# A change to a kernel

A Trainium2 kernel in raw Bass. Each change is traced through the code before it is run; then its result is given, and at the end why.

## The inputs

From the reference program:

~~~python
D_MODEL = 1024
BATCH = 1
SEQ = 256
DEPTH = 2
N_A = DEPTH // 2
N_B = DEPTH - N_A
CONV_WIDTH = 31
FFN_CONV_WIDTH = 3
D_FF = 2816
N_HEADS = 8
HEAD_DIM = D_MODEL // N_HEADS
WINDOWS = (128, 512, 2048)
DILATIONS = (1, 4, 16)
N_GROUPS = len(WINDOWS)
Q_WIDTH = N_GROUPS * N_HEADS * HEAD_DIM
BLOCK = 128
EPS = 1e-6
NEG_INF = -1e30
DEPTH_2 = 1
GRID_W = 64
CTX_LEN = 256
NH_M = 4
DQK_M = D_MODEL // 8
DV_M = D_MODEL // 4
MLSTM_CHUNK = 128
NH_D = 8
DH_D = D_MODEL // 16
Q_BLOCK = 128
ROPE_BASE = 10000.0
N_EXPERTS = 32
TOP_K = 4
D_FF_2 = D_MODEL
SWIGLU_LIMIT = 7.0
SWIGLU_ALPHA = 1.702
EXPERT_BLOCK = 128
NORM_EPS = 1e-6
SPLIT_SIZES = (NH_M * DQK_M, NH_M * DQK_M, NH_M * DV_M, 4 * NH_M, NH_M * DV_M,
               NH_D * 2 * DH_D, NH_D * 2 * DH_D, NH_D * 2 * DH_D, D_MODEL, D_MODEL)
IN_COLS = sum(SPLIT_SIZES)
_drawn_inputs = setup_inputs
def setup_inputs(seed=0):
    out = dict(first_inputs(seed))
    for name, value in second_inputs(seed + 1).items():
        if name != "x":
            out[name + "_2"] = value
    return out
def setup_inputs(seed=0):
    import zlib
    import numpy as np
    out = dict(_drawn_inputs(seed))
    spreads = {}
    factors = {'ffn_post_g': 3.363,
     'cm_b_in': 4.267,
     'cm_ln_b': 4.022,
     'kv_norm_g': 3.891,
     'ffn_dw_b': 4.194,
     'ctx_2': 2.962,
     'ada_b_2': 4.351,
     'norm1_g_2': 8.0,
     'norm2_g_2': 8.0,
     'mlstm_gate_b_2': 2.883,
     'mlstm_norm_g_2': 121.211,
     'diff_lambda_2': 8.0,
     'diff_norm_g_2': 40.819,
     'router_b_2': 36.247,
     'exp_b1_2': 38.282,
     'exp_b2_2': 200.0,
     'final_norm_g_2': 26.968}
    for name, (base, spread) in spreads.items():
        noise = np.random.default_rng([zlib.crc32(name.encode()), seed]).standard_normal(out[name].shape)
        drawn = base * np.exp(spread * noise) if base else spread * noise
        out[name] = jnp.asarray(drawn.astype(out[name].dtype))
    for name, factor in factors.items():
        out[name] = (out[name] * factor).astype(out[name].dtype)
    return out
~~~

## The kernel

This version passes the check below. Parts that the changes do not touch are left out, as marked.

~~~python
from contextlib import ExitStack
import numpy as np
import concourse.bass as bass
from concourse import mybir
P = 128
T = 256
D = 1024
KT = D // P
D_FF = 2816
FT = D_FF // P
TAPS = 31
GROUPS = 3
HEADS = 8
EXPERTS = 32
TOP_K = 4
CAP = 64
# ... lines 17 to 23 stand in the diff
UNIT_BANKS = 3
STAT = 3
WORK = 4
EPS = 1e-6
# ... lines 28 to 36 left out
AX = mybir.AxisListType
# ... lines 38 to 47 left out
FIRST_UNIT, SLABS_OF, UNITS_OF = {}, {}, {}
LOADS = []
_u = 0
for _n, _k, _w in SCHEDULE:
    FIRST_UNIT[_n], SLABS_OF[_n], UNITS_OF[_n] = _u, _k, _w
# ... lines 53 to 61 left out
SLAB_AT = {_at: _g for _g, _at in enumerate(LOADS)}
DENSE_SLABS, UNITS = len(LOADS), _u
# ... lines 64 to 127 left out
class Steps:
    def __init__(self, eng, sem):
        self.eng, self.sem, self.n, self.base = eng, sem, 0, 0
    def do(self, ins):
        self.n += 1
        ins.then_inc(self.sem, 1)
        return self.n
    def ended(self, upto=None):
        self.eng.wait_ge(self.sem, self.base + (self.n if upto is None else upto))
    def __call__(self, ins):
        self.do(ins)
        self.ended()
def build(nc, d_x, d_ctx, d_par, d_con, d_mmask, d_rows, d_gatew, d_routerw, d_b1, d_b2, d_cond, d_dense, d_experts, d_out):
    ctx = ExitStack()
    with ctx:
        sems = {}
        norms = ["n0", "ln", "n1", "n2", "n3", "n4", "n6", "n7", "n8", "nc", "n9"]
# ... lines 145 to 151 stand in the diff
            for i, s in enumerate(stages):
                shared[f"{s}_{kind}"] = (f"{kind}_from_{stages[0]}_on", i * count)
        def before(name):
            return shared.get(name, (name, 0))[1]
        def sem(name):
            name = shared.get(name, (name, 0))[0]
            if name not in sems:
                sems[name] = ctx.enter_context(nc.semaphore(name))
            return sems[name]
# ... lines 161 to 163 left out
        spare = sb("spare", 3 * SLAB)
        X = sb("X", KT * T)[:, :].rearrange("p (c t) -> p c t", c=KT)
# ... lines 166 to 169 left out
        arena = sb("arena", arena_n)
        small = sb("small", 512)
        banks = [ctx.enter_context(nc.psum_tensor(f"bank{i}", [P, 512], F32)) for i in range(8)]
        def C(name, n=128, at=0):
            return con[:, CON[name] + at:CON[name] + at + n]
        def par_col(name, i):
            return par[:, PAR[name] + i:PAR[name] + i + 1]
        def area(at, n):
            assert at + n <= arena_n, (at, n)
            return arena[:, at:at + n]
        def tiles(ap, c):
            return ap.rearrange("p (c t) -> p c t", c=c)
        ident, ones = C("ident"), C("ones")
        H = tiles(area(0, 2048), KT)
        SQ = tiles(area(2048, 2048), KT)
        RS = area(4096, 512)
        TMP = area(4608, 1024)
        NB = 5632
        PADW = TAPS - 1 + T
        G = tiles(area(NB, KT * PADW), KT)
# ... lines 190 to 207 left out
        UC = tiles(area(NB, 2048), KT)
# ... lines 209 to 227 left out
        DPT = tiles(area(NB, 1024), 4)
        GO, GA, SQM = (tiles(spare[:, SLAB * i:SLAB * (i + 1)], KT) for i in range(3))
        GB = tiles(area(NB + 6144, 2048), KT)
        YM = tiles(area(NB + 11264, 2048), KT)
# ... lines 232 to 258 stand in the diff
        EPS_COL = small[:, 120:121]
        EPS_D = small[:, 96:97]
        ONE_COL = small[:, 122:123]
        GS1 = tiles(small[:, 128:144], 8)
        GS2 = small[:, 144:152]
        LAM = small[:, 152:160]
# ... lines 265 to 279 stand in the diff
            eng.wait_ge(sem(f"unit{u % UNIT_BANKS}"), u // UNIT_BANKS + 1)
        def unit_half(eng, u, halves):
            eng.wait_ge(sem(f"read{u % UNIT_BANKS}"), 2 * (u // UNIT_BANKS) + halves)
        def read_sem(u):
# ... lines 284 to 287 left out
        def units_read(eng, name):
            last = FIRST_UNIT[name] + UNITS_OF[name]
            for u in range(last - UNIT_BANKS, last):
                unit_half(eng, u, 2)
# ... lines 292 to 295 left out
        def slab_used(eng, g):
            name, i = LOADS[g]
            if name == "ada":
                eng.wait_ge(sem("ada_done"), ada_products(i + 1))
            elif name == "gb":
                eng.wait_ge(sem("gb_done"), 2 * i + 2)
            elif UNITS_OF[name]:
                unit_ready(eng, FIRST_UNIT[name] + ((i + 1) * UNITS_OF[name] - 1) // SLABS_OF[name])
            else:
                eng.wait_ge(sem(name + "_slab"), before(name + "_slab") + i + 1)
        def extra_passes(eng):
# ... lines 307 to 319 stand in the diff
        for i in range(2):
            second.append((FIRST_UNIT["mq"] + i, [MQ[:, 2 * i + j, :] for j in range(2)]))
        for name, to in (("mk", MK), ("mv", MV), ("dq", DQ), ("dk", DK), ("dv", DV)):
# ... lines 323 to 336 left out
        def acc(c):
            return banks[WORK + c // 2][:, (c % 2) * T:(c % 2 + 1) * T]
        block = ctx.enter_context(nc.Block())
        @block.sync
        def _(sp):
            sp.dma_start(X, d_x).then_inc(sem("x_in"), 16)
# ... lines 343 to 348 stand in the diff
                    sp.dma_start(rows[:, :], d_rows).then_inc(sem("rows_in"), 16)
                    sp.dma_start(GW, d_gatew).then_inc(sem("gatew_in"), 16)
                if g == RING - 1:
                    sp.dma_start(CSR, tiles(d_cond, 2)).then_inc(sem("cond_in"), 16)
                if g == SLAB_AT["mq", 1]:
                    sp.wait_ge(sem("ffn1_out_slab"), before("ffn1_out_slab") + 11)
                    sp.dma_start(CT, d_ctx).then_inc(sem("ctx_in"), 16)
# ... lines 356 to 365 stand in the diff
            def expert_used(n, j):
                if j < 16:
# ... lines 368 to 396 stand in the diff
                w = slab(g).rearrange("p (k n) -> p k n", k=KT)
                slab_loaded(pe, g)
                if u >= UNIT_BANKS:
# ... lines 400 to 458 left out
            def attention():
                def scores(h):
                    if h:
                        pe.wait_ge(sem("att_masked"), 4 * h)
                    for qt, keys, ats in ((1, 256, (0, 256, 512)), (0, 128, (768, 896, 1024))):
                        for g in range(GROUPS):
                            at = ats[g]
# ... lines 466 to 585 left out
            for h in range(4):
# ... lines 587 to 609 left out
                for v in range(2):
                    for kt in range(4):
                        at = h * T + v * P
# ... lines 613 to 653 left out
                    pe.wait_ge(sem("d_out"), h)
# ... lines 655 to 658 left out
            def do_stat(first, end):
                for h in range(first, end):
                    pe.wait_ge(sem("do_sq"), before("do_sq") + h + 1)
# ... lines 662 to 665 left out
            pe.wait_ge(sem("d_out"), HEADS)
            stage("wa", HM, "a_out", count=1)
            do_stat(6, 8)
            stage("wa", HM, first=1, count=3)
# ... lines 670 to 709 stand in the diff
                    for c in range(4 * b, 4 * b + 4):
                        for t in range(2):
                            ins = nc.tensor.matmul(banks[4 + b][:, (c % 4) * P:(c % 4 + 1) * P], U2T[:, t, c * P:(c + 1) * P],
                                                   SEL[:, t, :], start=(t == 0), stop=(t == 1))
                    ins.then_inc(sem("gathered"), 1)
            def scatter(n):
                pe.wait_ge(sem("ye"), n * 2 + 1)
                pe.wait_ge(sem("sgt"), n + 1)
                for j in range(4):
                    pe.wait_ge(sem("scat_read"), n * 4 + (j + 1))
                    for c in (2 * j, 2 * j + 1):
# ... lines 721 to 742 stand in the diff
            def hidden(n):
                for c in range(4):
                    pe.wait_ge(sem("act"), n * 4 + (c + 3))
                    for j in range(2):
                        ins = nc.tensor.transpose(banks[6 + c // 2][:, (c % 2 * 2 + j) * P:(c % 2 * 2 + j + 1) * P],
# ... lines 748 to 789 stand in the diff
            scatter(n_end)
            pe.wait_ge(sem("scat_read"), n_end * 4 + 6)
            stat("n11", 0, mean)
        @block.scalar
        def _(act):
            def square(name, src, ready=None, sq=SQ):
                for c in range(KT):
                    if ready:
                        act.wait_ge(sem(ready), before(ready) + c + 1)
                    nc.scalar.activation(sq[:, c, :], src(c), ACT.Square).then_inc(sem(name + "_sq"), 1)
            def root(name, half):
                if before(name + "_root"):
                    act.wait_ge(sem(name + "_root"), before(name + "_root"))
                nc.scalar.activation(small[:, 121:122], EPS_COL, ACT.Sqrt)
                act.wait_ge(sem(name + "_sum"), before(name + "_sum") + 1)
                nc.scalar.activation(RS[:, half * T:(half + 1) * T], banks[STAT][:, half * T:(half + 1) * T],
                                     ACT.Sqrt, bias=EPS_COL).then_inc(sem(name + "_root"), 1)
            def ffn_in(layer):
                name = f"ffn{layer}_in"
                for j in range(FT + 1):
                    if j < FT:
# ... lines 811 to 814 left out
                        for half, buf in ((0, F_CA), (1, F_CG)):
                            c = half * FT + j
                            nc.scalar.activation(buf[:, j % 2, :], half_of(u, half), ACT.Identity,
                                                 bias=par_col("ffn_dw_b", layer * 44 + c),
# ... lines 819 to 824 left out
            def attention():
                def exps(h):
                    S, Pm, sm = A_S[h % 2], A_P[h % 2], A_SM[h % 2]
                    for i, (a, b) in enumerate(((0, 768), (768, 1152))):
# ... lines 829 to 831 left out
                        nc.scalar.activation(Pm[:, a:b], S[:, a:b], ACT.Exp, bias=sm[:, 2 + i:3 + i],
                                             accum_out=sm[:, 4 + i:5 + i]).then_inc(sem("att_exp"), 1)
# ... lines 834 to 851 left out
            for j in range(8):
                u = FIRST_UNIT["cm_in"] + j
                unit_ready(act, u)
                nc.scalar.activation(G[:, j, TAPS - 1:], half_of(u, 0), ACT.Identity,
                                     bias=par_col("cm_b_in", j)).then_inc(read_sem(u), 1)
                nc.scalar.activation(SG[:, j, :], half_of(u, 1), ACT.Sigmoid,
                                     bias=par_col("cm_b_in", 8 + j)).then_inc(read_sem(u), 1)
# ... lines 859 to 870 left out
            for j in range(8):
                u = FIRST_UNIT["cm_out"] + j // 2
                unit_ready(act, u)
                nc.scalar.activation(SQ[:, j, :], half_of(u, j % 2), ACT.Square,
                                     bias=par_col("cm_b_out", j)).then_inc(sem("n1_sq"), 1)
# ... lines 876 to 968 left out
            for h in range(HEADS):
# ... lines 970 to 978 left out
                nc.scalar.copy(DO[:, h, :], banks[2][:, 0:T]).then_inc(sem("d_out"), 1)
                act.wait_ge(sem("d_out"), h + 1)
                nc.scalar.activation(SQD[:, h, :], DO[:, h, :], ACT.Square).then_inc(sem("do_sq"), 1)
# ... lines 982 to 987 left out
            for b in range(4):
                act.wait_ge(sem("do_sum"), 1 if b < 3 else 2)
                nc.scalar.activation(RSD[:, 512 * b:512 * b + 512], banks[4 + b][:, :], ACT.Sqrt, bias=EPS_D,
                                     scale=(1.0 - LAM_INIT) ** -2).then_inc(sem("do_root"), 1)
            gate("ga", GA)
            gate("gb", GB)
            for c in range(KT):
                unit_half(act, FIRST_UNIT["wo"] + c // 2, c % 2 + 1)
# ... lines 996 to 1006 stand in the diff
                for b in range(2):
                    act.wait_ge(sem("gathered"), n * 2 + (b + 1))
                    nc.scalar.copy(XGT[:, 4 * b:4 * b + 4, :], tiles(banks[4 + b][:, :], 4)).then_inc(sem("xgt"), 1)
            def sigmoid(n, c):
# ... lines 1011 to 1017 stand in the diff
                act.wait_ge(sem("scattered"), n * 4 + 4)
                nc.scalar.copy(SGT, banks[4][:, 0:256]).then_inc(sem("sgt"), 1)
                sigmoid(n, 2)
                sigmoid(n, 3)
                spread(n + 1)
                act.wait_ge(sem("down"), n * 4 + 4)
                for b in range(2):
                    act.wait_ge(sem("act_t"), n * 2 + (b + 3))
                    nc.scalar.copy(ACTT[:, 4 * b:4 * b + 4, :], tiles(banks[6 + b][:, :], 4)).then_inc(sem("act_out"), 1)
                act.wait_ge(sem("down"), n * 4 + 8)
                for b in range(2):
# ... lines 1029 to 1036 stand in the diff
            V = nc.vector
            def rstd(name, half):
                dve.wait_ge(sem(name + "_root"), before(name + "_root") + 1)
                r = RS[:, half * T:(half + 1) * T]
# ... lines 1041 to 1112 left out
            def ada(first, end):
                for i in range(first, end):
                    slab_loaded(dve, SLAB_AT["ada", i])
                    w = tiles(slab(SLAB_AT["ada", i]), 2)
                    for j in range(2):
                        for v in range(2 if i < ADA_BOTH else 1):
# ... lines 1119 to 1121 left out
                            V.scalar_tensor_tensor(JUNK[:, n % 3, :], w[:, j, :], 1.0, CSR[:, v, :], ALU.mult, ALU.mult,
                                                   accum_out=MOD[:, 2 * i + j, v:v + 1]).then_inc(sem("ada_done"), 1)
# ... lines 1124 to 1319 left out
                V.tensor_tensor(HM[:, c, :], HM[:, c, :], GO[:, c, :], ALU.mult).then_inc(sem("a_out"), 1)
# ... lines 1321 to 1323 left out
                dve.wait_ge(sem("ga_sig"), c // 2 + 1)
                V.tensor_tensor(YM[:, c, :], GA[:, c, :], half_of(u, c % 2), ALU.mult).then_inc(read_sem(u), 1)
            for b in range(4):
                dve.wait_ge(sem("do_root"), b + 1)
# ... lines 1328 to 1332 left out
            for c in range(KT):
                me.ended(me.n - 3 + c // 2)
                V.scalar_tensor_tensor(DO[:, c, :], DO[:, c, :], par_col("d_norm", c), RSD[:, c * T:(c + 1) * T],
                                       ALU.mult, ALU.mult).then_inc(sem("b_out"), 1)
# ... lines 1337 to 1342 stand in the diff
                unit_ready(dve, u)
                if c >= 4:
                    dve.wait_ge(sem("ym"), c - 3)
                dve.wait_ge(sem("gb_sig"), c // 2 + 1)
                V.tensor_tensor(t[:, c % 4, :], GB[:, c, :], half_of(u, c % 2), ALU.mult).then_inc(read_sem(u), 1)
                unit_half(dve, u, c % 2 + 1)
                V.tensor_tensor(YM[:, c, :], YM[:, c, :], t[:, c % 4, :], ALU.add).then_inc(sem("ym"), 1)
            for c in range(KT):
                u = FIRST_UNIT["wo"] + c // 2
                unit_ready(dve, u)
                V.scalar_tensor_tensor(X[:, c, :], half_of(u, c % 2), MOD[:, 16 + c, 0:1], X[:, c, :], ALU.mult, ALU.add)\
                 .then_inc(read_sem(u), 1)
            units_read(dve, "wo")
# ... lines 1356 to 1440 stand in the diff
                moe.do(V.tensor_copy(POSC, POSA[:, :, bass.ds(n * 2, 4)]))
# ... lines 1442 to 1450 stand in the diff
                    dve.wait_ge(sem("act"), n * 4 + (c + 1))
                    dve.wait_ge(sem("up"), n * 8 + (2 * c + 2))
                    V.tensor_scalar(tiles(glu, 2), bank[:, :, 0, :], 7.0, None, ALU.min).then_inc(sem("up_read"), 1)
                    V.tensor_scalar(tiles(lin, 2), bank[:, :, 1, :], 7.0, -7.0, ALU.min, ALU.max)\
                     .then_inc(sem("up_read"), 1)
                    dve.wait_ge(sem("up_read"), n * 8 + (2 * c + 6))
                    moe(V.scalar_tensor_tensor(lin, lin, 1.0, glu, ALU.add, ALU.mult))
                    dve.wait_ge(sem("sig"), n * 4 + (c + 1))
                    if c == 0:
                        dve.wait_ge(sem("act_t"), n * 2 + 2)
                    V.tensor_tensor(ACTS[:, c, :], lin, sig, ALU.mult).then_inc(sem("act"), 1)
                    if c == 1:
                        add_scattered(n)
                dve.wait_ge(sem("up"), n * 8 + 8)
                one_hot((n + 1) % PAIRS)
                assert moe.n == MOE_STEPS
            passes(dve, body)
# ... lines 1468 to 1476 stand in the diff
    return w.reshape(KT, P, halves, n, 256 // halves).transpose(3, 1, 0, 2, 4).reshape(n, P, SLAB)
def columns(a):
    return np.ascontiguousarray(a).reshape(-1, P).T
# ... lines 1480 to 1528 left out
~~~

## The check

Each version is built for the chip and then run in the instruction-level simulator with its race detector on. The run must end, and the outputs must be finite and agree with the reference within bounds. A version can fail by a data race, a semaphore race, a deadlock, NaN or inf, wrong values, a read of memory that it has not written, or a refusal by the build. The simulator fills memory that was never written with NaN and refuses most reads of bytes that still belong to an earlier tile. The race detector takes semaphore waits and drains, with what follows from them, as order. Queue order serves between TensorE's matmuls and transposes, except in the row-tile case below; on another engine it does not order a compute instruction's write after an earlier compute instruction's read, whatever the distance. It also counts as data races, when nothing orders them, two engines on one PSUM bank and 32-partition quadrant, reads included; two matmuls from different row tiles of one tiling mode into one bank and quadrant; and two Pool instructions in which different Q7 cores both read or both write the same 16 partitions, the cores being counted from each operand's start partition. A wait on an engine's compute instruction covers its earlier compute instructions. Most reads of SBUF or PSUM bytes last written under another tensor's name are refused, padding included.

## Change 1, to the kernel above

~~~diff
--- before.py
+++ after.py
@@ -17,7 +17,7 @@
 PAIRS = EXPERTS // 2
 SLAB = 2048
 RING = 5
-EXPERT_RING = 12
+EXPERT_RING = 16
 ADA_SLABS = 24
 ADA_BOTH = 8
 ADA_EARLY = 12
@@ -145,7 +145,7 @@
         shared = {}
         for kind, count, stages in (
                 ("sq", KT, norms + ["hm", "do", "n10", "n11"]), ("sum", 1, norms + ["n10", "n11"]),
-                ("root", 1, norms + ["n10", "n11"]), ("x", KT, ["n1", "n3", "n6", "n8", "n11"]),
+                ("root", 1, norms + ["n10", "n11"]), ("x", KT, ["n1", "n3", "n6", "n8"]),
                 ("h", KT, ["n0", "n2", "n4", "n5", "n7", "n11"]), ("h", KT, ["ln", "nc", "n9", "n10"]),
                 ("p", KT, ["nc", "n9", "n10"]), ("tap", 2 * FT, ["ffn0", "ffn1"]), ("silu", FT, ["ffn0", "ffn1"]),
                 ("act", FT, ["ffn0", "ffn1"]), ("out_slab", FT // 2, ["ffn0", "ffn1"])):
@@ -232,27 +232,28 @@
         RSM = area(NB + 8192, 1024)
         RSD = area(NB + 14336, 2048)
         SQD = SQM
-        U2T = tiles(area(NB, 2048), 2)
-        YACC = tiles(area(NB + 2048, 2048), KT)
-        XGT = tiles(area(NB + 4096, 1024), KT)
-        GL, LN, SGM = (tiles(area(NB + 5120 + 512 * i, 512), 2) for i in range(3))
-        ACTT = tiles(area(NB + 6656, 1024), 8)
-        YE = area(NB + 7680, 1024)
-        SGT = area(NB + 8704, 256)
-        SEL = tiles(area(NB + 8960, 256), 2)
-        SELG = tiles(area(NB + 9216, 256), 2)
+        XGT = tiles(area(0, 1024), KT)
+        ACTT = tiles(area(1024, 1024), 8)
+        GL, LN, SGM = (tiles(area(2048 + 512 * i, 512), 2) for i in range(3))
+        SEL = tiles(area(3584, 256), 2)
+        SELG = tiles(area(3840, 256), 2)
+        MO = 4608
+        U2T = tiles(area(NB + 6144, 2048), 2)
+        ACTS = tiles(area(NB + 8192, 1024), 4)
+        YE = area(NB + 9216, 1024)
+        SGT = area(NB + 10240, 256)
+        RW = SGT.rearrange("p (k n) -> p k n", k=KT)
         NCOL = 4 * EXPERTS + 2
-        POSA = tiles(area(NB + 9472, 2 * NCOL), 2)
-        GATA = tiles(area(NB + 9472 + 2 * NCOL, 2 * NCOL), 2)
-        MO = NB + 9472 + 4 * NCOL
+        POSA = tiles(area(NB + 10496, 2 * NCOL), 2)
+        GATA = tiles(area(NB + 10496 + 2 * NCOL, 2 * NCOL), 2)
         POSC = tiles(area(MO + 32, 8), 2)
         GATC = tiles(area(MO + 40, 4), 2)
         NEXT = arena[:, MO + 44:MO + 45].bitcast(I32)
         SR = [area(MO + 64 + 64 * i, 64) for i in range(9)]
-        GTT = arena[0:EXPERTS, MO + 640:MO + 896]
-        MORE = [spare[:, SLAB * i:SLAB * (i + 1)] for i in range(3)] + [area(NB + 11264 + SLAB * i, SLAB) for i in range(4)]
-        B2 = arena[0:EXPERTS, NB + 19456:NB + 20480]
-        ACTS = tiles(area(NB + 19456, 1024), 4)
+        LGT = arena[0:EXPERTS, MO + 640:MO + 896]
+        MORE = [area(NB + at, SLAB) for at in (0, 2048, 4096, 17408, 19456, 13312, 15360)]
+        MORE += [spare[:, SLAB * i:SLAB * (i + 1)] for i in (0, 2, 1)]
+        LAST_SLOT = area(NB + 11264, SLAB)
         B1 = arena[0:EXPERTS, NB + 21504:NB + 23552]
         ONEH = arena[0:EXPERTS, MO + 896:MO + 1024]
         MOD = tiles(small[:, 0:96], 48)
@@ -265,15 +266,18 @@
         LW = small[:, 160:288]
         DMX, DNM, DDEN, DREC = ([small[:, 288 + 8 * i + 4 * b:292 + 8 * i + 4 * b] for b in range(2)] for i in range(4))
         GW = small[:, 320:448].rearrange("p (k n) -> p k n", k=KT)
-        RW = area(NB + 20480, 256).rearrange("p (k n) -> p k n", k=KT)
         def slab(g):
             return ring[:, (g % RING) * SLAB:(g % RING + 1) * SLAB]
         def expert_slab(j):
             q = j % EXPERT_RING
-            return slab(DENSE_SLABS + q) if q < RING else MORE[q - RING]
+            if q < len(MORE):
+                return MORE[q]
+            return slab(DENSE_SLABS + q - len(MORE)) if in_ring(q) else LAST_SLOT
+        def in_ring(q):
+            return len(MORE) <= q < len(MORE) + RING
         def slot_sem(j):
             q = j % EXPERT_RING
-            return sem(f"slab{(DENSE_SLABS + q) % RING if q < RING else q}")
+            return sem(f"slab{(DENSE_SLABS + q - len(MORE)) % RING}" if in_ring(q) else f"slot{q}")
         def slab_loaded(eng, g):
             eng.wait_ge(sem(f"slab{g % RING}"), 16 * (g // RING + 1))
         def unit_ready(eng, u):
@@ -307,13 +311,15 @@
             eng.wait_ge(sem("extra"), 1)
             return eng.value_load(NEXT[0:1, 0:1], min_val=0, max_val=3)
         def passes(eng, body, first=None):
-            with eng.Fori(0 if first is None else first, PAIRS) as p:
-                body(p)
+            with eng.Fori(0 if first is None else first, PAIRS // 2) as m:
+                for odd in range(2):
+                    body(m * 2, odd)
             extra = extra_passes(eng)
             loaded[eng] = extra
             with eng.If(extra > 0):
-                with eng.Fori(PAIRS, (extra + 1) * PAIRS) as n:
-                    body(n)
+                with eng.Fori(PAIRS // 2, (extra + 1) * (PAIRS // 2)) as m:
+                    for odd in range(2):
+                        body(m * 2, odd)
         def total_pairs(eng):
             return (loaded[eng] + 1) * PAIRS
         second = []
@@ -343,6 +349,8 @@
             first = CON["upto"]
             sp.dma_start(con[:, 0:first], d_con[:, 0:first]).then_inc(sem("con_in"), 16)
             sp.dma_start(par[:, :], d_par).then_inc(sem("par_in"), 16)
+            def first_load(j):
+                sp.dma_start(expert_slab(j), d_experts[j]).then_inc(slot_sem(j), 16)
             for g in range(DENSE_SLABS):
                 if g == 2:
                     sp.dma_start(con[:, first:NCON], d_con[:, first:NCON]).then_inc(sem("tables_in"), 16)
@@ -356,10 +364,24 @@
                 if g == SLAB_AT["dk", 0]:
                     sp.wait_ge(sem("n9_sum"), before("n9_sum") + 1)
                     sp.dma_start(MMASK, tiles(d_mmask, 4)).then_inc(sem("mmask_in"), 16)
-                if g == SLAB_AT["wa", 0]:
+                if g == SLAB_AT["wb", 1]:
                     sp.wait_ge(sem("d_pv"), HEADS)
+                    for j in range(5):
+                        first_load(j)
+                if g == SLAB_AT["wo", 0]:
+                    sp.wait_ge(sem("b_out"), KT)
+                    for j in range(5, 7):
+                        first_load(j)
+                    sp.wait_ge(sem("a_out"), KT)
+                    first_load(7)
+                    sp.wait_ge(sem("do_root"), 4)
+                    first_load(8)
+                    units_read(sp, "wa")
+                    first_load(9)
                     sp.dma_start(RW, d_routerw).then_inc(sem("routerw_in"), 16)
-                    sp.dma_start(B2, d_b2).then_inc(sem("b2_in"), 16)
+                if g == SLAB_AT["wo", 2]:
+                    sp.wait_ge(sem("ye"), 1)
+                    sp.dma_start(YE[0:EXPERTS, :], d_b2).then_inc(sem("b2_in"), 16)
                 if g >= RING:
                     slab_used(sp, g - RING)
                 sp.dma_start(slab(g), d_dense[g]).then_inc(sem(f"slab{g % RING}"), 16)
@@ -368,29 +390,31 @@
                     sp.wait_ge(sem("up"), n * 8 + (j // 2 + 1))
                 else:
                     sp.wait_ge(sem("down"), n * 4 + (4 + (j - 16) // 2 + 1))
-            for j in range(24):
-                if j < RING:
-                    slab_used(sp, DENSE_SLABS + j - RING)
-                elif j < EXPERT_RING:
-                    unit_ready(sp, FIRST_UNIT["wo"] + 3)
-                else:
-                    expert_used(0, j - EXPERT_RING)
-                sp.dma_start(expert_slab(j), d_experts[j]).then_inc(slot_sem(j), 16)
-                if j == RING:
-                    sp.dma_start(B1, d_b1).then_inc(sem("b1_in"), 16)
-            def body(n):
-                p = n % PAIRS
-                for j in range(24):
+            unit_ready(sp, FIRST_UNIT["wb"] + 3)
+            sp.dma_start(B1, d_b1).then_inc(sem("b1_in"), 16)
+            for r in range(RING):
+                slab_used(sp, DENSE_SLABS + r - RING)
+                first_load(len(MORE) + r)
+            unit_ready(sp, FIRST_UNIT["wo"] + 3)
+            first_load(EXPERT_RING - 1)
+            for j in range(EXPERT_RING, 48):
+                expert_used((j - EXPERT_RING) // 24, (j - EXPERT_RING) % 24)
+                first_load(j)
+            def body(p, odd):
+                for j in range(24 * odd, 24 * odd + 24):
                     if j < EXPERT_RING:
-                        expert_used(n - 1, j + 24 - EXPERT_RING)
+                        back = j + 48 - EXPERT_RING
+                        expert_used(p - 2 + back // 24, back % 24)
                     else:
-                        expert_used(n, j - EXPERT_RING)
-                    src = d_experts[bass.ds(p * 24 + j, 1)].rearrange("o p n -> (o p) n")
+                        back = j - EXPERT_RING
+                        expert_used(p + back // 24, back % 24)
+                    src = d_experts[bass.ds(p % PAIRS * 24 + j, 1)].rearrange("o p n -> (o p) n")
                     sp.dma_start(expert_slab(j), src).then_inc(slot_sem(j), 16)
             passes(sp, body, 1)
-            sp.wait_ge(sem("n11_h"), before("n11_h") + KT)
-            sp.dma_start(d_out, H).then_inc(sem("out_done"), 16)
-            sp.wait_ge(sem("out_done"), 16)
+            for c in range(0, KT, 2):
+                sp.wait_ge(sem("n11_h"), before("n11_h") + c + 2)
+                sp.dma_start(d_out[:, c:c + 2, :], H[:, c:c + 2, :]).then_inc(sem("out_done"), 16)
+            sp.wait_ge(sem("out_done"), 64)
         @block.tensor
         def _(pe):
             def product(u, g, src, token_major=False, wait_chunk=None):
@@ -670,40 +694,37 @@
             stage("wb", DO, "b_out")
             stage("wo", YM, "ym")
             stat("n10", 1, mean)
-            pe.wait_ge(sem("do_root"), 4)
-            for t in range(2):
-                for c in range(KT):
-                    if t == 0:
-                        pe.wait_ge(sem("n10_h"), before("n10_h") + c + 1)
-                    ins = nc.tensor.transpose(banks[4 + 2 * t + c // 4][:, (c % 4) * P:(c % 4 + 1) * P],
-                                              H[:, c, t * P:(t + 1) * P], ident)
-                    if c % 4 == 3:
-                        ins.then_inc(sem("u2_tr"), 1)
             units_read(pe, "wo")
             pe.wait_ge(sem("routerw_in"), 16)
+            for k in range(KT):
+                pe.wait_ge(sem("n10_h"), before("n10_h") + k + 1)
+                ins = nc.tensor.matmul(banks[0][0:EXPERTS, 0:T], RW[:, k, :], H[:, k, :], start=(k == 0), stop=(k == KT - 1))
+            ins.then_inc(sem("logits_t"), 1)
+            pe.wait_ge(sem("do_root"), 4)
+            def turn_tokens(b):
+                for c in range(4 * (b % 2), 4 * (b % 2) + 4):
+                    ins = nc.tensor.transpose(banks[4 + b][:, (c % 4) * P:(c % 4 + 1) * P],
+                                              H[:, c, b // 2 * P:(b // 2 + 1) * P], ident)
+                ins.then_inc(sem("u2_tr"), 1)
+            turn_tokens(0)
+            pe.wait_ge(sem("lgt"), 1)
             for t in range(2):
-                for k in range(KT):
-                    ins = nc.tensor.matmul(banks[0][:, 32 * t:32 * t + 32], H[:, k, t * P:(t + 1) * P], RW[:, k, :],
-                                           start=(k == 0), stop=(k == KT - 1))
+                ins = nc.tensor.transpose(banks[2][:, 32 * t:32 * t + 32], LGT[:, t * P:(t + 1) * P],
+                                          ident[0:EXPERTS, 0:EXPERTS])
             ins.then_inc(sem("logits"), 1)
-            pe.wait_ge(sem("chosen"), 2)
-            M0, M1 = SR[0][:, 0:32], SR[0][:, 32:64]
-            nc.tensor.matmul(banks[1][:, 0:32], C("before"), M0, start=True, stop=True)
-            nc.tensor.matmul(banks[1][:, 32:64], ones, M0, start=True, stop=False)
-            nc.tensor.matmul(banks[1][:, 32:64], C("before"), M1, start=False, stop=True)
-            nc.tensor.matmul(banks[1][:, 64:96], ones, M0, start=True, stop=False)
-            nc.tensor.matmul(banks[1][:, 64:96], ones, M1, start=False, stop=True).then_inc(sem("places"), 1)
-            pe.wait_ge(sem("gate_w"), 2)
+            for b in range(1, 4):
+                turn_tokens(b)
+            pe.wait_ge(sem("chosen"), 1)
+            M0 = SR[0][:, 0:32]
+            nc.tensor.matmul(banks[1][:, 0:64], C("before"), SR[0], start=True, stop=False, skip_group_check=True)
+            for to in (32, 64):
+                nc.tensor.matmul(banks[1][:, to:to + 32], ones, M0, start=False, stop=to == 32, skip_group_check=True)
+            nc.tensor.matmul(banks[1][:, 64:96], ones, SR[0][:, 32:64], start=False, stop=True, skip_group_check=True)\
+                .then_inc(sem("places"), 1)
+            pe.wait_ge(sem("gate_w"), 1)
             for t in range(2):
                 ins = nc.tensor.transpose(banks[2][0:EXPERTS, t * P:(t + 1) * P], SR[1][:, 32 * t:32 * t + 32], ident)
             ins.then_inc(sem("gate_t"), 1)
-            pe.wait_ge(sem("gtt"), 1)
-            pe.wait_ge(sem("b2_in"), 16)
-            pe.wait_ge(sem("u2_out"), 4)
-            for c in range(KT):
-                ins = nc.tensor.matmul(acc(c), B2[:, c * P:(c + 1) * P], GTT, start=True, stop=True)
-                if c % 2:
-                    ins.then_inc(sem("b2_done"), 1)
             def gather(n):
                 pe.wait_ge(sem("sel"), n + 1)
                 for b in range(2):
@@ -721,22 +742,23 @@
                         ins = nc.tensor.matmul(banks[6 + j % 2][:, (c % 2) * T:(c % 2 + 1) * T], YE[:, c * P:(c + 1) * P],
                                                SGT, start=True, stop=True)
                     ins.then_inc(sem("scattered"), 1)
-            def expert_loaded(n, j):
+            def expert_loaded(p, j):
                 q = j % EXPERT_RING
-                earlier = (DENSE_SLABS + q) // RING if q < RING else 0
-                pe.wait_ge(slot_sem(j), n * (16 * 24 // EXPERT_RING) + 16 * (earlier + j // EXPERT_RING + 1))
-            def up(n, first, end):
+                earlier = (DENSE_SLABS + q - len(MORE)) // RING if in_ring(q) else 0
+                pe.wait_ge(slot_sem(j), p * (16 * 24 // EXPERT_RING) + 16 * (earlier + j // EXPERT_RING + 1))
+            def up(p, odd, first, end):
+                n = p + odd
                 for i in range(first, end):
                     if i % 2 == 0:
                         pe.wait_ge(sem("up_read"), n * 8 + (i + 2))
                     for e in range(2):
                         o = banks[i // 2 % 2][e * CAP:(e + 1) * CAP, i % 2 * T:(i % 2 + 1) * T]
                         nc.tensor.matmul(o, ONEH[:, e * CAP:(e + 1) * CAP], B1[:, i * T:(i + 1) * T], start=True, stop=False)
-                        expert_loaded(n, 2 * i + e)
+                        expert_loaded(p, 24 * odd + 2 * i + e)
                     for k in range(KT):
                         for e in range(2):
                             o = banks[i // 2 % 2][e * CAP:(e + 1) * CAP, i % 2 * T:(i % 2 + 1) * T]
-                            w = expert_slab(2 * i + e).rearrange("p (k n) -> p k n", k=KT)
+                            w = expert_slab(24 * odd + 2 * i + e).rearrange("p (k n) -> p k n", k=KT)
                             ins = nc.tensor.matmul(o, XGT[:, k, e * CAP:(e + 1) * CAP], w[:, k, :],
                                                    start=False, stop=(k == KT - 1))
                     ins.then_inc(sem("up"), 1)
@@ -748,42 +770,45 @@
                                                   ACTS[:, c, j * P:(j + 1) * P], ident)
                     if c % 2:
                         ins.then_inc(sem("act_t"), 1)
-            def down(n):
+            def down(p, odd):
+                n = p + odd
                 pe.wait_ge(sem("ye"), n * 2 + 1)
                 for i in range(4):
                     for e in range(2):
-                        expert_loaded(n, 16 + 2 * i + e)
+                        expert_loaded(p, 24 * odd + 16 + 2 * i + e)
                     if i % 2 == 0:
                         pe.wait_ge(sem("act_out"), n * 2 + (i // 2 + 1))
                     for kk in range(2):
                         k = 2 * i + kk
                         for half in range(2):
                             for e in range(2):
-                                w = expert_slab(16 + 2 * i + e).rearrange("p (k n) -> p k n", k=2)
+                                w = expert_slab(24 * odd + 16 + 2 * i + e).rearrange("p (k n) -> p k n", k=2)
                                 ins = nc.tensor.matmul(banks[2 + half][e * CAP:(e + 1) * CAP, :],
                                                        ACTT[:, k, e * CAP:(e + 1) * CAP],
                                                        w[:, kk, half * 512:(half + 1) * 512], start=(k == 0), stop=(k == 7))
                     ins.then_inc(sem("down"), 1)
-            def body(n):
+            def body(p, odd):
+                n = p + odd
                 pe.wait_ge(sem("hot"), n * 2 + 2)
                 pe.wait_ge(sem("xgt"), n * 2 + 2)
-                up(n, 0, 4)
+                up(p, odd, 0, 4)
                 scatter(n)
                 pe.wait_ge(sem("selg"), n + 1)
                 for t in range(2):
                     ins = nc.tensor.transpose(banks[4][:, t * P:(t + 1) * P], SELG[:, t, :], ident)
                 ins.then_inc(sem("selg_t"), 1)
-                up(n, 4, 8)
+                up(p, odd, 4, 8)
                 pe.wait_ge(sem("sgt"), n + 2)
                 gather(n + 1)
                 pe.wait_ge(sem("scat_read"), n * 4 + 6)
                 hidden(n)
-                down(n)
+                down(p, odd)
             pe.sem_inc(sem("down"), 4)
             pe.sem_inc(sem("act_t"), 2)
             pe.wait_ge(sem("b1_in"), 16)
+            pe.wait_ge(sem("b2_in"), 16)
             pe.sem_inc(sem("selg_t"), 1)
-            pe.wait_ge(sem("b2_read"), 4)
+            pe.wait_ge(sem("u2_out"), 4)
             gather(0)
             passes(pe, body)
             n_end = total_pairs(pe)
@@ -996,11 +1021,13 @@
                 nc.scalar.activation(SQ[:, c, :], X[:, c, :], ACT.Square).then_inc(sem("n10_sq"), 1)
             root("n10", 1)
             shifted("n10", 0, 24, H)
+            act.wait_ge(sem("logits_t"), 1)
+            nc.scalar.copy(LGT, banks[0][0:EXPERTS, 0:T]).then_inc(sem("lgt"), 1)
             for b in range(4):
                 act.wait_ge(sem("u2_tr"), b + 1)
                 nc.scalar.copy(U2T[:, b // 2, (b % 2) * 512:(b % 2 + 1) * 512], banks[4 + b][:, :]).then_inc(sem("u2_out"), 1)
+            act.wait_ge(sem("top"), 1)
             for t in range(2):
-                act.wait_ge(sem("top"), t + 1)
                 nc.scalar.activation(SR[1][:, 32 * t:32 * t + 32], SR[2][:, 32 * t:32 * t + 32], ACT.Exp,
                                      bias=SR[5][:, 4 + t:5 + t]).then_inc(sem("gate_exp"), 1)
             def spread(n):
@@ -1011,7 +1038,8 @@
                 act.wait_ge(sem("up_read"), n * 8 + (2 * c + 5))
                 act.wait_ge(sem("act"), n * 4 + (c + 1))
                 nc.scalar.activation(SGM[:, c % 2, :], GL[:, c % 2, :], ACT.Sigmoid, scale=1.702).then_inc(sem("sig"), 1)
-            def body(n):
+            def body(p, odd):
+                n = p + odd
                 sigmoid(n, 0)
                 sigmoid(n, 1)
                 act.wait_ge(sem("selg_t"), n + 2)
@@ -1029,8 +1057,14 @@
                     nc.scalar.copy(YE[:, 512 * b:512 * b + 512], banks[2 + b][:, :]).then_inc(sem("ye"), 1)
             spread(0)
             passes(act, body)
-            square("n11", lambda c: X[:, c, :], "n11_x")
-            root("n11", 0)
+            n_end = total_pairs(act)
+            act.wait_ge(sem("n11_root"), before("n11_root"))
+            nc.scalar.activation(small[:, 121:122], EPS_COL, ACT.Sqrt)
+            for c in range(KT):
+                act.wait_ge(sem("scat_read"), n_end * 4 + (3 + c // 2))
+                nc.scalar.activation(SQ[:, c, :], X[:, c, :], ACT.Square).then_inc(sem("n11_sq"), 1)
+            act.wait_ge(sem("n11_sum"), before("n11_sum") + 1)
+            nc.scalar.activation(RS[:, 0:T], banks[STAT][:, 0:T], ACT.Sqrt, bias=EPS_COL).then_inc(sem("n11_root"), 1)
         @block.vector
         def _(dve):
             me = Steps(dve, sem("dve_steps"))
@@ -1337,6 +1371,7 @@
             for c in range(2, KT):
                 gated_a(c)
             units_read(dve, "wa")
+            V.memset(YE, 0.0).then_inc(sem("ye"), 1)
             t = tiles(TMP, 4)
             for c in range(KT):
                 u = FIRST_UNIT["wb"] + c // 2
@@ -1356,85 +1391,91 @@
             modulated("n10", rstd("n10", 1), X, lambda c: GS2[:, c:c + 1], H)
             me.do(V.memset(POSA[:, :, :], -1.0))
             me.do(V.memset(GATA[:, :, :], 0.0))
-            me(V.memset(SR[3][:, 32:64], 1.0))
+            me.do(V.memset(SR[3][:, 32:64], 1.0))
+            for e in range(2):
+                V.tensor_copy(ONEH[:, e * CAP:(e + 1) * CAP], ident[0:EXPERTS, e:e + 1].to_broadcast([EXPERTS, CAP]))\
+                    .then_inc(sem("hot"), 1)
+            me.ended()
             dve.wait_ge(sem("logits"), 1)
-            me(V.tensor_tensor(tiles(SR[2], 2), tiles(banks[0][:, 0:64], 2),
+            halves = lambda a: tiles(a, 2)
+            wide = lambda a: a.to_broadcast([P, 2, EXPERTS])
+            best = SR[3][:, 0:16].rearrange("p (t n) -> p t n", t=2)
+            need = SR[5][:, 2:4]
+            me(V.tensor_tensor(halves(SR[2]), halves(banks[2][:, 0:64]),
                                rows[:, 272:304].unsqueeze(1).to_broadcast([P, 2, EXPERTS]), ALU.add))
             for t in range(2):
-                at = slice(32 * t, 32 * t + 32)
-                logit, best = SR[2][:, at], SR[3][:, 8 * t:8 * t + 8]
-                me(V.max(best, logit))
-                V.tensor_scalar(SR[5][:, 4 + t:5 + t], best[:, 0:1], -1.0, None, ALU.mult).then_inc(sem("top"), 1)
-                me.do(V.tensor_scalar(SR[4][:, at], logit, best[:, 3:4], None, ALU.is_gt))
-                me(V.tensor_scalar(SR[6][:, at], logit, best[:, 3:4], None, ALU.is_equal))
-                me(V.tensor_reduce(SR[5][:, t:t + 1], SR[4][:, at], AX.X, ALU.add))
-                me.do(V.tensor_scalar(SR[5][:, 2 + t:3 + t], SR[5][:, t:t + 1], -1.0, float(TOP_K), ALU.mult, ALU.add))
-                me(V.tensor_tensor_scan(SR[7][:, at], SR[3][:, 32:64], SR[6][:, at], 0.0, ALU.mult, ALU.add))
-                me(V.scalar_tensor_tensor(SR[8][:, at], SR[7][:, at], SR[5][:, 2 + t:3 + t], SR[6][:, at],
-                                          ALU.is_le, ALU.mult))
-                V.tensor_tensor(SR[0][:, at], SR[4][:, at], SR[8][:, at], ALU.add).then_inc(sem("chosen"), 1)
+                me.do(V.max(best[:, t, :], SR[2][:, 32 * t:32 * t + 32]))
+            me.ended()
+            V.tensor_scalar(SR[5][:, 4:6], best[:, :, 0], -1.0, None, ALU.mult).then_inc(sem("top"), 1)
+            me.do(V.tensor_tensor(halves(SR[4]), halves(SR[2]), wide(best[:, :, 3:4]), ALU.is_gt))
+            me.do(V.tensor_tensor(halves(SR[6]), halves(SR[2]), wide(best[:, :, 3:4]), ALU.is_equal))
+            me.ended(me.n - 1)
+            me.do(V.tensor_reduce(SR[5][:, 0:2], halves(SR[4]), AX.X, ALU.add))
+            me.ended(me.n - 1)
             for t in range(2):
-                at = slice(32 * t, 32 * t + 32)
-                dve.wait_ge(sem("chosen"), t + 1)
-                dve.wait_ge(sem("gate_exp"), t + 1)
-                me(V.scalar_tensor_tensor(SR[7][:, at], SR[1][:, at], 1.0, SR[0][:, at], ALU.mult, ALU.mult,
-                                          accum_out=SR[5][:, 6 + t:7 + t]))
-                me(V.reciprocal(SR[5][:, 8 + t:9 + t], SR[5][:, 6 + t:7 + t]))
-                V.tensor_scalar(SR[1][:, at], SR[7][:, at], SR[5][:, 8 + t:9 + t], None, ALU.mult)\
-                 .then_inc(sem("gate_w"), 1)
+                me.do(V.tensor_tensor_scan(SR[7][:, 32 * t:32 * t + 32], SR[3][:, 32:64], SR[6][:, 32 * t:32 * t + 32],
+                                           0.0, ALU.mult, ALU.add))
+            me.ended(me.n - 2)
+            me.do(V.tensor_scalar(need, SR[5][:, 0:2], -1.0, float(TOP_K), ALU.mult, ALU.add))
+            me.ended()
+            me(V.tensor_tensor(halves(SR[8]), halves(SR[7]), wide(need.unsqueeze(2)), ALU.is_le))
+            me(V.tensor_tensor(SR[8], SR[8], SR[6], ALU.mult))
+            V.tensor_tensor(SR[0], SR[4], SR[8], ALU.add).then_inc(sem("chosen"), 1)
+            dve.wait_ge(sem("chosen"), 1)
+            dve.wait_ge(sem("gate_exp"), 2)
+            me(V.tensor_tensor(SR[7], SR[1], SR[0], ALU.mult))
+            me(V.tensor_reduce(SR[5][:, 6:8], halves(SR[7]), AX.X, ALU.add))
+            me(V.reciprocal(SR[5][:, 8:10], SR[5][:, 6:8]))
+            V.tensor_tensor(halves(SR[1]), halves(SR[7]), wide(SR[5][:, 8:10].unsqueeze(2)), ALU.mult)\
+                .then_inc(sem("gate_w"), 1)
             dve.wait_ge(sem("places"), 1)
-            full = SR[5][:, 16:17]
-            me(V.tensor_reduce(full, banks[1][:, 64:96], AX.X, ALU.max))
-            me(V.tensor_scalar(SR[5][:, 17:18], full, float(CAP), None, ALU.is_gt))
-            me(V.scalar_tensor_tensor(SR[5][:, 18:19], full, 2.0 * CAP, SR[5][:, 17:18], ALU.is_gt, ALU.add))
-            V.scalar_tensor_tensor(NEXT, full, 3.0 * CAP, SR[5][:, 18:19], ALU.is_gt, ALU.add).then_inc(sem("extra"), 1)
-            for t in range(2):
-                me.do(V.scalar_tensor_tensor(SR[8][:, 32 * t:32 * t + 32], banks[1][:, 32 * t:32 * t + 32], 1.0,
-                                             SR[0][:, 32 * t:32 * t + 32], ALU.add, ALU.mult))
-            me.ended()
-            for r in range(4):
-                me.do(V.tensor_scalar(POSA[:, :, 32 * r:32 * r + 32], tiles(SR[8], 2), -1.0 - CAP * r, None, ALU.add))
-                if r == 0:
-                    dve.wait_ge(sem("gate_w"), 2)
-                me.do(V.tensor_copy(GATA[:, :, 32 * r:32 * r + 32], tiles(SR[1], 2)))
-            dve.wait_ge(sem("gate_t"), 1)
-            V.tensor_copy(GTT, banks[2][0:EXPERTS, 0:256]).then_inc(sem("gtt"), 1)
-            me.ended()
-            moe = Steps(dve, sem("moe_steps"))
-            def select(to, cols, weight=None, signal=None):
+            me(V.scalar_tensor_tensor(SR[8], banks[1][:, 0:64], 1.0, SR[0], ALU.add, ALU.mult))
+            me(V.tensor_scalar(POSA[:, :, 0:32], halves(SR[8]), -1.0, None, ALU.add))
+            def select(to, at, cols, weight=None, signal=None):
                 for t in range(2):
                     for e in range(2):
-                        ins = V.tensor_scalar(to[:, t, e * CAP:(e + 1) * CAP], C("slot", CAP), POSC[:, t, cols + e:cols + e + 1],
+                        ins = V.tensor_scalar(to[:, t, e * CAP:(e + 1) * CAP], C("slot", CAP), at[:, t, cols + e:cols + e + 1],
                                               weight[:, t, e:e + 1] if weight is not None else None, ALU.is_equal,
                                               ALU.mult if weight is not None else ALU.bypass)
                         if t and e:
                             ins.then_inc(sem(signal), 1)
+            select(SEL, POSA, 0, signal="sel")
+            full = SR[5][:, 16:17]
+            me.do(V.memset(SGT, 0.0))
+            me.do(V.tensor_reduce(full, banks[1][:, 64:96], AX.X, ALU.max))
+            me.ended()
+            me(V.tensor_scalar(SR[5][:, 17:18], full, float(CAP), None, ALU.is_gt))
+            me(V.scalar_tensor_tensor(SR[5][:, 18:19], full, 2.0 * CAP, SR[5][:, 17:18], ALU.is_gt, ALU.add))
+            V.scalar_tensor_tensor(NEXT, full, 3.0 * CAP, SR[5][:, 18:19], ALU.is_gt, ALU.add).then_inc(sem("extra"), 1)
+            dve.wait_ge(sem("gate_t"), 1)
+            V.tensor_copy(SGT[0:EXPERTS, :], banks[2][0:EXPERTS, 0:256]).then_inc(sem("sgt"), 1)
+            dve.wait_ge(sem("gate_w"), 1)
+            for r in range(4):
+                if r:
+                    me.do(V.tensor_scalar(POSA[:, :, 32 * r:32 * r + 32], halves(SR[8]), -1.0 - CAP * r, None, ALU.add))
+                me.do(V.tensor_copy(GATA[:, :, 32 * r:32 * r + 32], halves(SR[1])))
+            me.ended()
+            moe = Steps(dve, sem("moe_steps"))
             def one_hot(p):
                 for e in range(2):
                     V.tensor_copy(ONEH[:, e * CAP:(e + 1) * CAP], ident[0:EXPERTS, bass.ds(p * 2 + e, 1)]
                                   .to_broadcast([EXPERTS, CAP])).then_inc(sem("hot"), 1)
-            me(V.tensor_copy(POSC[:, :, 2:4], POSA[:, :, 0:2]))
-            select(SEL, 2, signal="sel")
-            one_hot(0)
-            for b in range(4):
-                dve.wait_ge(sem("b2_done"), b + 1)
-                V.tensor_copy(YACC[:, 2 * b:2 * b + 2, :], tiles(banks[4 + b][:, :], 2)).then_inc(sem("b2_read"), 1)
-            V.memset(YE, 0.0).then_inc(sem("ye"), 1)
-            V.memset(SGT, 0.0).then_inc(sem("sgt"), 1)
             dve.sem_inc(sem("up_read"), 4)
             dve.sem_inc(sem("act"), 2)
             dve.sem_inc(sem("scat_read"), 2)
             dve.sem_inc(sem("moe_steps"), 1)
-            dve.wait_ge(sem("b2_read"), 4)
             dve.wait_ge(sem("sel"), 1)
             MOE_STEPS = 6
             def add_scattered(n):
                 dve.wait_ge(sem("scat_read"), n * 4 + 2)
                 for j in range(4):
                     dve.wait_ge(sem("scattered"), n * 4 + (j + 1))
-                    V.tensor_tensor(YACC[:, 2 * j:2 * j + 2, :], YACC[:, 2 * j:2 * j + 2, :],
-                                    tiles(banks[6 + j % 2][:, :], 2), ALU.add).then_inc(sem("scat_read"), 1)
-            def body(n):
+                    for c in (2 * j, 2 * j + 1):
+                        ins = V.scalar_tensor_tensor(X[:, c, :], banks[6 + j % 2][:, c % 2 * T:(c % 2 + 1) * T],
+                                                     MOD[:, 40 + c, 0:1], X[:, c, :], ALU.mult, ALU.add)
+                    ins.then_inc(sem("scat_read"), 1)
+            def body(p, odd):
+                n = p + odd
                 moe.n, moe.base = 0, n * MOE_STEPS + 1
                 dve.wait_ge(sem("sel"), n + 1)
                 moe.ended(0)
@@ -1442,9 +1483,9 @@
                 moe.do(V.tensor_copy(GATC, GATA[:, :, bass.ds(n * 2, 2)]))
                 moe.ended()
                 dve.wait_ge(sem("selg_t"), n + 1)
-                select(SELG, 0, GATC, "selg")
+                select(SELG, POSC, 0, GATC, "selg")
                 dve.wait_ge(sem("gathered"), n * 2 + 2)
-                select(SEL, 2, signal="sel")
+                select(SEL, POSC, 2, signal="sel")
                 for c in range(4):
                     glu, lin, sig = GL[:, c % 2, :], LN[:, c % 2, :], SGM[:, c % 2, :]
                     bank = banks[c % 2][:, :].rearrange("p (i g n) -> p i g n", i=2, g=2)
@@ -1468,9 +1509,6 @@
             n_end = total_pairs(dve)
             add_scattered(n_end)
             dve.wait_ge(sem("scat_read"), n_end * 4 + 6)
-            for c in range(KT):
-                V.scalar_tensor_tensor(X[:, c, :], YACC[:, c, :], MOD[:, 40 + c, 0:1], X[:, c, :], ALU.mult, ALU.add)\
-                 .then_inc(sem("n11_x"), 1)
             normed("n11", rstd("n11", 0), lambda c: ("final", c))
 def slabs(w, halves=1):
     n = w.shape[1] // 256
~~~

### Trace

1. The hunks in order.
   - `EXPERT_RING` goes from 12 to 16.
   - `n11` leaves the shared `x` names.
   - The MoE buffers move. XGT, ACTT, GL, LN, SGM, SEL and SELG go into arena 0..4096, the H and SQ space. MO becomes 4608, the TMP space. U2T, ACTS, YE and SGT/RW go to NB+6144..10496, and POSA/GATA follow. YACC, B2 and GTT go.
   - `expert_slab`/`slot_sem` get ten MORE slots, five ring slots and LAST_SLOT.
   - `passes` runs two pairs per trip.
   - SP loads experts earlier, puts b2 into YE, and stores the output in four DMAs.
   - PE computes transposed logits, places in four matmuls, and drops the b2 product.
   - ACT copies LGT and squares X at the tail.
   - DVE batches the routing and adds scattered data into X.

2. Slot arithmetic. One trip loads 48 slabs and 48/16 = 3 per slot. `p * (16 * 24 // EXPERT_RING)` is 24p, so p=2 gives 48 = 3 loads of 16. A middle case is p=6, j=20: q=4, wait 144+32=176, that is 9 earlier loads plus the second of this trip. For ring q=10+r, `earlier` is (DENSE_SLABS+r)//5, which equals the number of dense slabs in that residue. The counts agree.

3. Slot reuse. In the prefix, j=16..47 waits `expert_used((j-16)//24, (j-16)%24)`. In the body with p=2, j=0: back=32, so pair 1, slab 8, the load 16 before (48-16=32=24+8). With j=15: back=47, pair 1, slab 23. With j=16: back=0, pair p. The last normal trip is p=14, with source rows 14*24..14*24+47 = 336..383. In the extra loop, `p % PAIRS * 24 + j` with p=16 begins at 0. All are in range.

4. Does every slot receive its first load? Loads 0..4, 5..6, 7, 8, 9, then `len(MORE) + r` = 10..14, then 15. Yes, each once.

5. Early loads against live data. j=7 is spare 0 = GO, last read with `a_out`, and SP waits `a_out` KT. j=8 is spare 2 = SQD, read by the PE sums, and `do_root` 4 follows those. j=9 is spare 1 = GA, whose reader increments `read_sem` of wa, covered by `units_read(sp, "wa")`. j=5,6 cover NB+13312..17408, which holds RSD (14336..16384); `b_out` KT follows its last read. LAST_SLOT is YM's bytes, and `unit_ready(... "wo" + 3)` means PE has read them. j=0..4 cover NB..6144 and 17408..21504 after `d_pv`. DPT fits that; the placement of HM and DO is in left-out lines.

6. Can SP's new waits block? At wo,0 it waits `b_out`, `a_out`, `do_root` and the wa reads, which need wa and earlier slabs. At wo,2 it waits `ye` 1, which DVE raises after `units_read(dve, "wa")`, with no need of wo. The ada slabs' schedule is left out; nothing printed closes a cycle.

7. YE and SGT as the b2 term. DVE memsets YE and increments `ye`; SP waits it, then writes rows 0:32; PE waits `b2_in` before the loop. SGT is memset and ended, then rows 0:32 get the transposed gates with `sgt` 1. `scatter(0)` waits `ye` 1 and `sgt` 1 and gives b2 transposed times gates, with zeros in the other 96 rows. RW shares SGT's bytes, but DVE waited `logits`, which comes after PE's RW reads. ACT's first YE write waits `down` 8, after scatter(0).

8. Router. `RW[:, k, :]` stationary and H moving give [32,256] in bank 0, in the wo-unit banks freed by `units_read(pe, "wo")`. ACT copies it to LGT, and PE waits `lgt`. Two transposes give [128,32] in bank 2. Gate transposes overwrite bank 2 only after `gate_w`, so after DVE's read. Turned tokens use banks 4..7 after `do_root` 4, and each is signalled.
   ACT copies all four banks before waiting `top`; PE issues turns 1..3 without needing `top`, so no cycle forms.

9. Places. The first matmul with start=True clears bank 1 and writes columns 0:64. `ones, M0` into 32:64 finds set bits and adds; into 64:96 it finds clear bits and overwrites; the last adds M1. As the Trainium skill's PSUM page states, two accumulation groups open at once in one bank and quadrant cannot both clear, and that holds here. The columns are before·M0, before·M1+ones·M0, and the totals.

10. DVE routing order. After `is_gt` and `is_equal`, `ended(n-1)` covers `is_gt` for the reduce; the next `ended(n-1)` covers `is_equal` for the scans; `ended(n-2)` covers the reduce for `need`; then a full `ended` precedes the comparison. `(SR7 <= need) * SR6 + SR4` matches the former formula. The exp bias is -max for both t, behind `top`. SR7, its sum and the reciprocal are each fully waited. SR[3]'s ones lie at 32:64 and `best` at 0:16, apart. Two tensor inputs start at partition 0, and only one is in PSUM each time.

11. SEL is now selected before bank 1's totals are reduced, so could PE overwrite bank 1 early? `gather(0)` uses banks 4 and 5. `up` at i=0 needs `up_read` 2, raised by `dve.sem_inc` after `me.ended()`, hence after the reduce. Closed.

12. H and SQ reuse. XGT lies on H, and ACT writes it after `gathered`, which follows all PE reads of H. GL/LN/SEL lie on SQ, read by the n10 stat before `logits`. LGT at 5248..5504 and ONEH at 5504..5632 end exactly at NB=5632. POSA/GATA end at NB+11016, below 11264.

13. MO on TMP. DVE's `t` finished before the wo products, which DVE waited for. Does `modulated("n10", ...)` leave TMP under read by ACT when SR[3] and ONEH are written? Its body is left out; both it and `shifted` are given H, which points to in-place work, and nothing printed shows a TMP read there.

14. X accumulation. DVE waits `scat_read` 4n+2 before reading X again: 2 seeded, plus 4 per earlier pass, so the previous writes are complete. The increment sits on the second of each pair and covers the first. PE's bank 6/7 waits keep their counts.

15. Tail. ACT waits `scat_read` n_end*4+3+c//2; c=0 needs j=0 and c=7 needs +6, all four. SQ overwrites GL..SELG; `scatter(n_end)` and its adds come after every PE and DVE use. PE's stat writes bank 3 after scatter's `ye` 2n_end+1, so ACT has read it. DVE writes H over XGT after `n11_root`, which depends on PE's finished sums. The output DMAs wait c+2 and total 64.

16. Unrolled indices. `bass.ds(n * 2, 4)` at n=63 ends at 130 = NCOL. `one_hot((n + 1) % PAIRS)` at n=15 gives 0. PE waits `hot` 2n+2, with 2 raised early in place of `one_hot(0)`; the PE reader of ONEH is covered by `up` 8n+8.

17. No fault was found in the printed lines. The riskiest access is the b2 DMA into YE ahead of scatter(0), closed by `sp.wait_ge(sem("ye"), 1)` and `pe.wait_ge(sem("b2_in"), 16)`. What remains is the left-out placement of HM and DO beneath early loads and YE, where a data race would be the likeliest failure. The forecast is a pass.

Verdict before the run: it passes the check (chance of passing: 80 in 100).

### Result

The version passed the check. It also gave the right result on a Trainium2 chip.

## Why change 1 passed

A near version failed with a data race:

~~~text
RaceCondition: Single-core race (core 0)
WRITE(spare) without proper synchronization with prior op READ(spare) which is DVE instruction #1071, but this WRITE is only synchronized with DVE instructions through #1070. The current op is SDMA packets on HWDGE queue of SP (qSPDynamicHW) engines 0,1,2,3,4,5,6,7,8,9,10,11,12,13,14,15 (#199 on engine 0).
Prior Instruction I-10604 : DVE TensorTensor wait:S[ga_sig]>=2 out=[dt.float32@arena_set+17408:[[29400, 128], [1, 256]]] in=[dt.float32@spare_set+2560:[[6144, 128], [1, 256]], dt.float32@bank1_set:[[512, 128], [1, 256]]] op=AluOpType.mult  update:S[read1]++1
[cut]
~~~

From that version to this one:

~~~diff
--- before.py
+++ after.py
@@ -253,5 +253,5 @@
         LGT = arena[0:EXPERTS, MO + 640:MO + 896]
         MORE = [area(NB + at, SLAB) for at in (0, 2048, 4096, 17408, 19456, 13312, 15360)]
-        MORE += [spare[:, SLAB * i:SLAB * (i + 1)] for i in range(3)]
+        MORE += [spare[:, SLAB * i:SLAB * (i + 1)] for i in (0, 2, 1)]
         LAST_SLOT = area(NB + 11264, SLAB)
         B1 = arena[0:EXPERTS, NB + 21504:NB + 23552]
~~~

The tight place is the order in which SP fills the three blocks of `spare`, whose last readers are on DVE (blocks 0 and 1) and PE (block 2). `first_load(8)` comes after the waits on `b_out` KT, `a_out` KT and `do_root` 4, none of which covers `gated_a(2)` and later; `first_load(9)` comes after `units_read(sp, "wa")`. With `for i in (0, 2, 1)`, load 8 lands on block 2, which is SQM/SQD. Its last readers, the PE sums, precede `do_root` 4. Load 9 lands on block 1, which is GA, and `units_read` covers the DVE products that read GA.

The near version used `range(3)`, so load 8 went to GA. Its message shows the exposed read: `spare_set+2560` is 2048 + 512, chunk 2 of GA. The output `arena_set+17408` is 5632 + 11264 + 512, chunk 2 of YM. The wait `S[ga_sig]>=2` and the update of `read1` match `gated_a(2)`. `do_root` is raised by ACT and does not follow these DVE products. The wait on `b_out` KT covers DVE only up to the last `b_out` product, which stands just before `gated_a(2)`; this fits the message, in which the write was ordered only through DVE #1070, not #1071. That the writer was load 8 is likely; the message names only an SP DMA packet.

The deciding rule comes from the message: a DMA's write over bytes that another engine's compute instruction has read needs a wait that covers that read. The code supplies it through `read_sem(u)` and `units_read(sp, "wa")`. The result on the chip was also right.

The trace in hindsight. The forecast was right. Step 5 decided it: it matched loads 7, 8 and 9 to GO, SQD and GA and named `a_out`, `do_root` and `units_read(sp, "wa")` as their guards. Step 17 ranked the b2 DMA into YE as riskiest, while the near run broke at GA.

Step 5 on HM and DO, step 6 on the ada slabs and step 13 on TMP rested on left-out lines. The passing run settles these doubts for the simulator: no race or deadlock was reported.

To carry over. When DMA loads are moved earlier into buffers still in use, match each load's slot, in list order, to the last reader of exactly those bytes, and check that the waits before that load cover that very reader: a wait on an earlier instruction of the same engine, as `b_out` was here, is not enough. Reordering the slot list alone can make or break the match.
